# A change to a kernel

A Trainium2 kernel in Tile. Each change is traced through the code before it is run; then its result is given, and at the end why.

## The inputs

From the reference program:

~~~python
D_MODEL = 1024
BATCH = 1
SEQ = 1024
DEPTH = 1
CHUNK = 64
N_META = 16
D_MIX = D_MODEL
D_LRU = D_MIX // 2
D_ATT = D_MIX - D_LRU
N_ATT_HEADS = 4
ATT_VDIM = D_ATT // N_ATT_HEADS
ATT_QKDIM = ATT_VDIM // 2
D_QK = N_ATT_HEADS * 2 * ATT_QKDIM
ROT_DIM = ATT_QKDIM // 4
ROPE_THETA = 500000.0
N_LRU_BLOCKS = 8
LRU_BLOCK = D_LRU // N_LRU_BLOCKS
CONV_W = 4
LRU_C = 8.0
Q_BLOCK = 128
EPS = 1e-6
SUBLN_EPS = 1e-5
D_IN = 2 * D_QK + D_ATT + D_ATT + D_LRU + D_LRU
kernel_name = "hybrid_diffattn_rglru_meta_chunk_causal"
_first_inputs = setup_inputs
_narrow_inputs = setup_inputs
~~~

The reference program's inputs, by name, type and shape:

~~~text
x: float32 [1, 1024, 1024]
meta_tokens: float32 [16, 1024]
norm_w: float32 [1, 1024]
w_in: float32 [1, 1024, 3072]
conv_w: float32 [1, 4, 512]
conv_b: float32 [1, 512]
w_rgate: float32 [1, 8, 64, 64]
b_rgate: float32 [1, 512]
w_igate: float32 [1, 8, 64, 64]
b_igate: float32 [1, 512]
lru_L: float32 [1, 512]
lambda_q1: float32 [1, 64]
lambda_k1: float32 [1, 64]
lambda_q2: float32 [1, 64]
lambda_k2: float32 [1, 64]
subln_w: float32 [1, 128]
w_out: float32 [1, 1024, 1024]
final_norm_w: float32 [1024]
~~~

## The kernel

This version passes the check below. Parts that the changes do not touch are left out, as marked.

~~~python
from contextlib import ExitStack
import numpy as np
import concourse.bass as bass
import concourse.tile as tile
from concourse import mybir
from concourse._compat import with_exitstack
F32 = mybir.dt.float32
F32R = mybir.dt.float32r
F16 = mybir.dt.float16
BF16 = mybir.dt.bfloat16
AF = mybir.ActivationFunctionType
OP = mybir.AluOpType
AX = mybir.AxisListType
P = 128
NM = 16
S = 1024
T = NM + S
D = 1024
KC = D // P
NT = S // P
NH = 4
NMAP = 8
NB = 4
LAM_INIT = 0.2
EPS = 1e-6
SUBLN_EPS = 1e-5
LOG2E = 1.4426950408889634
NEG = -3.0e38
G_XL, G_GL, G_Q, G_K, G_GA, G_V = range(6)
@with_exitstack
def hybrid_layer_kernel(ctx: ExitStack, tc: tile.TileContext, xT, x, metaT, meta, w6, nwT,
                        par, wg, lamv, subw, w_out, fnw, cosT, sinT, ident, sel, bmask, out):
    nc = tc.nc
    V, A, G, PE = nc.vector, nc.scalar, nc.gpsimd, nc.tensor
    dma = nc.sync.dma_start
    const = ctx.enter_context(tc.tile_pool(name="const", bufs=1))
    big = ctx.enter_context(tc.tile_pool(name="big", bufs=1))
    dram = ctx.enter_context(tc.tile_pool(name="dram", bufs=1, space=bass.MemoryType.DRAM))
    psS = ctx.enter_context(tc.tile_pool(name="psS", bufs=2, space=bass.MemoryType.PSUM))
    psM = ctx.enter_context(tc.tile_pool(name="psM", bufs=3, space=bass.MemoryType.PSUM))
    psO = ctx.enter_context(tc.tile_pool(name="psO", bufs=1, space=bass.MemoryType.PSUM))
    ctx.enter_context(tc.manual_schedule())
    BUFS = {"X": 16, "W": 10, "raw": 6, "work": 12, "K": 4, "V": 4}
    def slot(tag, shape, dt=F32, name=None):
        return big.tile(shape, dt, tag=tag, bufs=BUFS[tag], name=name or tag)
    def cst(shape, dt=F32, name=None):
        return const.tile(shape, dt, name=name)
    def bank(shape, dt=F32, name="psm"):
        return psM.tile(shape, dt, tag="M", name=name)
    def two_banks():
        return psS.tile([P, S], F32, tag="S", name="pss")
    bg = []
    credit = [0.0]
    chains = []
    def chain(g):
        chains.append(g)
    def tick(us):
        for g in list(chains):
            if next(g, "end") == "end":
                chains.remove(g)
        credit[0] = min(credit[0] + us, 4.0)
        while bg and bg[0][0] <= credit[0]:
            c, f = bg.pop(0)
            credit[0] -= c
            if f is None:
                break
            f()
    def later(*items):
        bg.extend(items)
    def soon(*items):
        bg[0:0] = items
    CH = 1.3
    nw = cst([P, KC], name="nw")
    dma(nw, nwT)
    xs, wt = {}, {}
    f2 = {g: cst([P, KC], name=f"f2_{g}") for g in (G_Q, G_K, G_V)}
    ss = cst([P, NT + 1], name="ss")
    V.memset(ss, 1.0)
    def xk(hl, h, k):
        return xs[hl, h, k // 2][:, k % 2, :]
    def load_x(k, h):
        c = slice(h * 512, (h + 1) * 512)
        if k % 2 == 0:
            for hl in range(2):
                xs[hl, h, k // 2] = slot("X", [P, 2, 512], F32R, name="xs")
        r = slot("work", [P, 512], name="xraw")
        dma(r, xT[k * P:(k + 1) * P, c])
        hi, lo = xk(0, h, k), xk(1, h, k)
        A.activation(hi, r, AF.Copy, scale=nw[:, k:k + 1])
        V.scalar_tensor_tensor(lo, r, nw[:, k:k + 1], hi.bitcast(F32), op0=OP.mult, op1=OP.subtract)
    raws = {}
    def fetch_w(g, k):
        r = raws[g, k] = slot("raw", [P, 512], name="wraw")
        dma(r, w6[g, k * P:(k + 1) * P, :])
    def split_w(g, k):
        r = raws.pop((g, k))
        w = slot("W", [P, 2, 512], F32R, name="w")
        A.activation(w[:, 0, :], r, AF.Copy)
        if g in f2:
            A.activation(w[:, 1, :], r, AF.Square, scale=nw[:, k:k + 1], accum_out=f2[g][:, k:k + 1])
        V.tensor_tensor(w[:, 1, :], r, w[:, 0, :].bitcast(F32), op=OP.subtract)
        wt[g, k] = w
    def load_xt(t):
        n = P if t < NT else NM
        r = slot("work", [n, D], name="xt")
        dma(r, x[t * P:(t + 1) * P, :] if t < NT else meta)
        A.activation(r, r, AF.Square, accum_out=ss[:n, t:t + 1])
    def fm_step(ps, g, b, k, h):
        w = wt[g, k]
        c = slice(b * P, (b + 1) * P)
        PE.matmul(ps, w[:, 0, c], xk(0, h, k), start=(k == 0), stop=False)
        PE.matmul(ps, w[:, 0, c], xk(1, h, k), start=False, stop=False)
        PE.matmul(ps, w[:, 1, c], xk(0, h, k), start=False, stop=(k == KC - 1))
    def fm_block(g, b):
        ps = two_banks()
        for k in range(KC):
            for h in range(2):
                fm_step(ps[:, h * 512:(h + 1) * 512], g, b, k, h)
            yield ps
    def tm_step(ps, g, t, k):
        h, c = t // 4, slice(t % 4 * P, (t % 4 + 1) * P)
        w = wt[g, k]
        PE.matmul(ps, xk(0, h, k)[:, c], w[:, 0, :], start=(k == 0), stop=False)
        PE.matmul(ps, xk(1, h, k)[:, c], w[:, 0, :], start=False, stop=False)
        PE.matmul(ps, xk(0, h, k)[:, c], w[:, 1, :], start=False, stop=(k == KC - 1))
    def meta_mm(ps, g, k):
        PE.matmul(ps, xm[:, k, :], wt[g, k][:, 0, :], start=(k == 0), stop=False)
        PE.matmul(ps, xm[:, k, :], wt[g, k][:, 1, :], start=False, stop=(k == KC - 1))
    def meta_rows(ps):
        m = slot("raw", [2 * NM, 512], name="mrows")
        A.copy(m, ps)
        return m
    def meta_cols(m):
        ps = bank([P, 4, NM], name="psmc")
        for b in range(4):
            PE.matmul(ps[:, b, :], m[:, b * P:(b + 1) * P], sl[:, 0:NM], start=True, stop=True)
        mc = cst([P, 4, NM], name="mcol")
        V.tensor_copy(mc, ps)
        return mc
    def head_start(k):
        fetch_w(G_XL, k)
        split_w(G_XL, k)
        load_x(k, 0)
        load_x(k, 1)
    pxa, pxb = two_banks(), two_banks()
    px6, px7, px8 = (bank([P, 512], name="psx") for _ in range(3))
    px9 = psO.tile([P, 512], F32, tag="O", name="psx4")
# ... lines 148 to 203 left out
    rstd = cst([P, NT + 1], name="rstd")
    V.tensor_scalar(ss, ss, 1.0 / D, EPS, op0=OP.mult, op1=OP.add)
    G.tensor_tensor(rstd, ss, pw[:, :NT + 1], op=OP.pow)
    r_d = dram.tile([1, T], F32, name="r_d")
    rt = r_d.tensor
    dma(bass.AP(tensor=rt, offset=r_d.offset, ap=[[1, NM], [1, 1]]), rstd[:NM, NT:NT + 1])
    dma(bass.AP(tensor=rt, offset=r_d.offset + NM, ap=[[1, P], [P, NT]]), rstd[:, 0:NT])
    Rb = slot("V", [P, T], name="Rb")
    dma(Rb, bass.AP(tensor=rt, offset=r_d.offset, ap=[[0, P], [1, T]]))
    def last_two(b):
        for k in (KC - 2, KC - 1):
            for h in range(2):
                fm_step(halves[b][h], G_XL, b, k, h)
    XL = [slot("work", [P, T], name="XL") for _ in range(NB)]
    def xl_evac(b):
        if b < 2:
            V.tensor_tensor(XL[b][:, NM:], (pxa, pxb)[b], Rb[:, NM:], op=OP.mult)
        else:
            for h in range(2):
                s = slice(NM + h * 512, NM + (h + 1) * 512)
                V.tensor_tensor(XL[b][:, s], halves[b][h], Rb[:, s], op=OP.mult)
# ... lines 225 to 250 left out
    V.tensor_tensor(lnsw, lnsw, nlam, op=OP.max)
    V.tensor_scalar(lnsw, lnsw, float(T), 1.0, op0=OP.mult, op1=OP.add)
# ... lines 253 to 255 left out
    V.tensor_scalar(z, e, 2.0, None, op0=OP.add)
    V.reciprocal(z, z)
    V.tensor_tensor(z, z, e, op=OP.mult)
    z2 = cst([P, NB], name="spz2")
    V.tensor_tensor(z2, z, z, op=OP.mult)
# ... lines 261 to 263 left out
        V.tensor_tensor(sp4, sp4, z2, op=OP.mult)
        V.tensor_scalar(sp4, sp4, 1.0 / c, None, op0=OP.add)
    V.scalar_tensor_tensor(sp4, sp4, 2.0, z, op0=OP.mult, op1=OP.mult)
    V.scalar_tensor_tensor(sp4, nL, 0.0, sp4, op0=OP.max, op1=OP.add)
    V.tensor_scalar(sp4, sp4, 4.0, None, op0=OP.mult)
    wgr = slot("V", [P, NB, 2, P], name="wgr")
    dma(wgr, wg)
    cosR = slot("K", [P, T], name="cosR")
    dma(cosR, cosT)
    sinR = slot("K", [P, T], name="sinR")
# ... lines 274 to 280 left out
    def xl_meta():
        mc = meta_cols(mrx)
        for b in range(NB):
            V.tensor_tensor(XL[b][:, 0:NM], mc[:, b, :], Rb[:, 0:NM], op=OP.mult)
    sc = cst([P, 3], name="sc")
    isc = cst([P, 3], name="isc")
    def f16_scale(g):
        j = {G_Q: 0, G_K: 1, G_V: 2}[g]
        ps = bank([P, KC], name="psf")
        PE.matmul(ps, ones, f2[g], start=True, stop=True)
        f = cst([P, 1], name=f"f{g}")
        V.tensor_reduce(f, ps, axis=AX.X, op=OP.add)
        V.tensor_scalar(f, f, 2.0 ** -80, 2.0 ** -20, op0=OP.max, op1=OP.mult)
        G.tensor_tensor(sc[:, j:j + 1], f, pw[:, 0:1], op=OP.pow)
        V.reciprocal(isc[:, j:j + 1], sc[:, j:j + 1])
    lru_d = dram.tile([P, NB, 2, S], F32R, name="lru_d")
    L = [{} for _ in range(NB)]
    def lru_conv(b):
        xx = XL[b]
        def init():
            c = L[b]["c"] = slot("work", [P, T], name="xc")
            A.activation(c, xx, AF.Identity, scale=pr[:, b, 3:4], bias=pr[:, b, 4:5])
        def tap(j):
            c, o = L[b]["c"], 3 - j
            V.scalar_tensor_tensor(c[:, o:], xx[:, :T - o], pr[:, b, j:j + 1], c[:, o:],
                                   op0=OP.mult, op1=OP.add)
        later((0, init), (1.2, lambda: tap(2)), (1.2, lambda: tap(1)), (1.2, lambda: tap(0)))
    def lru_split(b):
        def hi():
            L[b]["ch"] = slot("K", [P, S], F32R, name="xch")
            L[b]["cl"] = slot("K", [P, S], F32R, name="xcl")
            A.copy(L[b]["ch"], L[b]["c"][:, NM:])
        def lo():
            V.tensor_tensor(L[b]["cl"], L[b]["c"][:, NM:], L[b]["ch"].bitcast(F32), op=OP.subtract)
        later((0, hi), (1.15, lo))
    def lru_gates(b):
        def gate(j, h):
            ch, cl = L[b]["ch"], L[b]["cl"]
            if h == 0:
                L[b]["ti"[j]] = slot("work", [P, T], name=f"gate{j}")
            r, bias = L[b]["ti"[j]], pr[:, b, 5 + j:6 + j]
            if h == 2:
                ps = bank([P, NM], name="psgm")
                PE.matmul(ps, wgr[:, b, j, :], L[b]["c"][:, 0:NM], start=True, stop=True)
                A.activation(r[:, 0:NM], ps, AF.Sigmoid, bias=bias)
                return
            ps = bank([P, 512], name="psg")
            s = slice(h * 512, (h + 1) * 512)
            PE.matmul(ps, wgh[:, b, j, :], ch[:, s], start=True, stop=False)
            PE.matmul(ps, wgh[:, b, j, :], cl[:, s], start=False, stop=False)
            PE.matmul(ps, wgl[:, b, j, :], ch[:, s], start=False, stop=True)
            A.activation(r[:, NM + h * 512:NM + (h + 1) * 512], ps, AF.Sigmoid, bias=bias)
        def tanh():
            t = L[b]["t"]
            A.activation(t, t, AF.Tanh, scale=sp4[:, b:b + 1])
            a = L[b]["a"] = slot("work", [P, T], name="a")
            A.activation(a, t, AF.Identity, bias=1.0)
        for j in range(2):
            for h in range(3):
                later((0, lambda j=j, h=h: gate(j, h)), (0, None))
        later((0, tanh))
    def lru_decay(b):
        def rec(q):
            s = slice(q * 208, (q + 1) * 208)
            V.reciprocal(L[b]["a"][:, s], L[b]["a"][:, s])
        def ic():
            V.tensor_tensor(L[b]["i"], L[b]["i"], L[b]["c"], op=OP.mult)
        later(*[(1.35, lambda q=q: rec(q)) for q in range(5)], (1.15, ic))
    def lru_scan(b):
        def root():
            A.activation(L[b]["t"], L[b]["t"], AF.Sqrt, scale=2.0 ** 116, bias=e16)
        def mult():
            t = L[b]["t"]
            V.scalar_tensor_tensor(t, t, 2.0 ** -57, L[b]["a"], op0=OP.mult, op1=OP.mult)
            A.activation(L[b]["a"], L[b]["a"], AF.Identity, scale=2.0, bias=mone)
        def drive():
            t, i = L[b]["t"], L[b]["i"]
            V.tensor_tensor(t[:, 1:], t[:, 1:], i[:, 1:], op=OP.mult)
            V.tensor_copy(t[:, 0:1], i[:, 0:1])
        def scan():
            V.tensor_tensor_scan(L[b]["i"], L[b]["a"], L[b]["t"], 0.0, op0=OP.mult, op1=OP.add)
        return [(0, root), (1.2, mult), (1.2, drive), (1.15, scan)]
    def gl_evac(b, ps):
        def scale():
            g = L[b]["g"] = slot("work", [P, S], name="gl")
            V.tensor_tensor(g, ps, Rb[:, NM:], op=OP.mult)
            sg = L[b]["s"] = slot("work", [P, S], name="gls")
            A.activation(sg, g, AF.Sigmoid)
        def silu():
            V.tensor_tensor(L[b]["g"], L[b]["g"], L[b]["s"], op=OP.mult)
        return [(1.13, scale)], [(1.13, silu)]
    def lru_out(b):
        def mul():
            g = L[b]["g"]
            V.tensor_tensor(g, g, L[b]["i"][:, NM:], op=OP.mult)
            yh = L[b]["yh"] = slot("work", [P, S], F32R, name="yh")
            A.copy(yh, g)
            nc.gpsimd.dma_start(lru_d[:, b, 0, :], yh)
        def lo():
            yl = slot("work", [P, S], F32R, name="yl")
            V.tensor_tensor(yl, L[b]["g"], L[b]["yh"].bitcast(F32), op=OP.subtract)
            nc.gpsimd.dma_start(lru_d[:, b, 1, :], yl)
        later((1.13, mul), (1.13, lo))
    qk_d = {G_Q: dram.tile([NMAP, P, S], F16, name="q_d"), G_K: dram.tile([NMAP, P, T], F16, name="k_d")}
    def qk_evac(g, b, ps):
        n0 = NM if g == G_Q else 0
        n = T - n0
        j = 0 if g == G_Q else 1
        d = qk_d[g]
        B = {}
        def rope0():
            B["f"], B["tmp"] = slot("work", [P, n], name="qk"), slot("work", [P, n], name="ropet")
            V.tensor_tensor(B["f"][:, NM - n0:], ps, cosR[:, NM:], op=OP.mult)
        def rope1(a):
            o, i = slice(a, a + 64), slice(64 - a, 128 - a)
            V.tensor_tensor(B["tmp"][o, NM - n0:], ps[i], sinR[i, NM:], op=OP.mult)
        def rope2():
            f, tmp = B["f"], B["tmp"]
            if g == G_K:
                m = kst["mc"]
                V.tensor_tensor(f[:, 0:NM], m[:, 0, :], cosR[:, 0:NM], op=OP.mult)
                for a in (0, 64):
                    o, i = slice(a, a + 64), slice(64 - a, 128 - a)
                    V.tensor_tensor(tmp[o, 0:NM], m[i, 0, :], sinR[i, 0:NM], op=OP.mult)
            V.tensor_tensor(f, f, tmp, op=OP.add)
        def scale():
            f = B["f"] = slot("work", [P, n], name="qk")
            V.tensor_tensor(f[:, NM - n0:], ps, Rb[:, NM:], op=OP.mult)
            if g == G_K:
                V.tensor_tensor(f[:, 0:NM], kst["mc"][:, b, :], Rb[:, 0:NM], op=OP.mult)
        def store(hl, o):
            if b == 0:
                for half in range(2):
                    nc.gpsimd.dma_start(d[:, hl * 64 + half * 8:hl * 64 + half * 8 + 8, :],
                                        o[half * 64:(half + 1) * 64, :])
            else:
                r0 = hl * 64 + 16 * b
                nc.gpsimd.dma_start(d[:, r0:r0 + 16, :], o)
        def hi():
            h = B["h"] = slot("work", [P, n], F16, name="f16h")
            A.activation(h, B["f"], AF.Copy, scale=sc[:, j:j + 1])
            store(0, h)
        def lo():
            o = slot("work", [P, n], F16, name="f16l")
            V.scalar_tensor_tensor(o, B["f"], sc[:, j:j + 1], B["h"], op0=OP.mult, op1=OP.subtract)
            store(1, o)
        if b == 0:
            first = [(1.15, rope0), (1.15, lambda: rope1(0)), (1.15, lambda: rope1(64))]
            if g == G_K:
                first += [(0, None), (0.2, k_meta)]
            first.append((1.15, rope2))
        else:
            first = [(1.15, scale)]
        return first + [(0, hi), (1.2, lo)]
    kst = {}
    def k_meta():
        ps = bank([P, 4, NM], name="psmc")
        m = kst["rows"]
        for b in range(4):
            PE.matmul(ps[:, b, :], m[:, b * P:(b + 1) * P], sl[:, 0:NM], start=True, stop=True)
        kst["mc"] = cst([P, 4, NM], name="mcol")
        V.tensor_copy(kst["mc"], ps)
    def tables():
        V.tensor_tensor(cosR, cosR, Rb, op=OP.mult)
        V.tensor_tensor(sinR, sinR, Rb, op=OP.mult)
    def gate_weights():
        nonlocal wgh, wgl
        wgh = slot("V", [P, NB, 2, P], F32R, name="wgh")
        wgl = slot("V", [P, NB, 2, P], F32R, name="wgl")
        A.copy(wgh, wgr)
        V.tensor_tensor(wgl, wgr, wgh.bitcast(F32), op=OP.subtract)
        V.tensor_copy(idh, idf)
    def masks():
        V.memset(mask, 0.0)
        V.memset(mask[0:64, T - 64:], NEG)
    def run_group(g, nxt, evac):
        plan = {}
        for k in range(KC):
            at = 16 + 5 + 2 * k if k < 2 else 24 + k - 2
            plan.setdefault(at, []).append((0.6, lambda k=k: split_w(nxt, k)))
            plan.setdefault(at - 5, []).append((0, lambda k=k: fetch_w(nxt, k)))
        n = 0
        for b in range(4):
            for ps in fm_block(g, b):
                soon(*plan.get(n, []))
                n += 1
                tick(CH)
            evac(b, ps)
    wgh = wgl = None
    later((0.6, xl_meta), (2.3, tables), (1.15, gate_weights))
    lru_conv(0)
    lru_split(0)
    lru_conv(1)
    lru_gates(0)
    later((0.6, masks))
    lru_split(1)
    lru_conv(2)
# ... lines 478 to 481 left out
    lru_decay(1)
    later(*lru_scan(0))
    later(*lru_scan(1))
    def k_evac(b, ps):
        if b == 0:
            f16_scale(G_K)
            psm = bank([2 * NM, 512], name="psmr")
            for k in range(KC):
                meta_mm(psm, G_K, k)
            kst["rows"] = meta_rows(psm)
        soon(*qk_evac(G_K, b, ps))
    run_group(G_K, G_GL, k_evac)
    def g_evac(b, ps):
        first, second = gl_evac(b, ps)
        soon(*first)
        bg[min(len(bg), 3):min(len(bg), 3)] = second
        if b == 0:
            lru_out(0)
            lru_gates(2)
            lru_split(3)
        if b == 1:
            lru_out(1)
            lru_decay(2)
            lru_gates(3)
            later(*lru_scan(2))
        if b == 2:
            lru_out(2)
            lru_decay(3)
            later(*lru_scan(3))
        if b == 3:
            lru_out(3)
    run_group(G_GL, G_Q, g_evac)
    def q_evac(b, ps):
        if b == 0:
            f16_scale(G_Q)
        soon(*qk_evac(G_Q, b, ps))
    run_group(G_Q, G_V, q_evac)
    K = []
    def load_k():
        for m in range(0, NMAP, 2):
            kt = slot("K", [P, 2, T], F16, name="kst")
            dma(kt, qk_d[G_K][m:m + 2].rearrange("m p t -> p m t"))
            K.extend([kt[:, 0, :], kt[:, 1, :]])
    esc = cst([P, 1], name="esc")
    nesc = cst([P, 1], name="nesc")
    rsv = cst([P, NT + 1], name="rsv")
    vt = {}
    def v_tile(t):
        ps = bank([P, 512], name="psv")
        for k in range(KC):
            tm_step(ps, G_V, t, k)
            if k % 2 and k < KC - 1:
                yield
        if t // 2 not in vt:
            vt[t // 2] = slot("V", [P, 2, 2, 512], F16, name="v")
        d = vt[t // 2]
        A.activation(d[:, t % 2, 0, :], ps, AF.Copy, scale=rsv[:, t:t + 1])
        V.scalar_tensor_tensor(d[:, t % 2, 1, :], ps, rsv[:, t:t + 1], d[:, t % 2, 0, :],
                               op0=OP.mult, op1=OP.subtract)
        yield
    ga_d = dram.tile([NT, P, 512], F32, name="ga_d")
    def ga_tile(t):
        ps = bank([P, 512], name="psga")
        for k in range(KC):
            tm_step(ps, G_GA, t, k)
            if k % 2 and k < KC - 1:
                yield
        g = slot("raw", [P, 512], name="ga")
        A.activation(g, ps, AF.Copy, scale=rstd[:, t:t + 1])
        nc.gpsimd.dma_start(ga_d[t], g)
        ga_done.append(t)
        yield
    gates = {}
    ga_done = []
    def silu_gates(ts):
        while len(ga_done) < NT:
            yield
        gs = []
        for t in ts:
            g = slot("W", [P, 2, NH, P], name="gate")
            dma(g, ga_d[t - 1:t + 1].rearrange("t p (h d) -> p t h d", h=NH))
            gs.append(g)
        for _ in range(4):
            yield
        sgs = []
        for g in gs:
            sg = slot("W", [P, 2, NH, P], name="gsig")
            A.activation(sg, g, AF.Sigmoid)
            sgs.append(sg)
        yield
        for t, g, sg in zip(ts, gs, sgs):
            V.tensor_tensor(g, g, sg, op=OP.mult)
            gates[t], gates[t - 1] = g[:, 1], g[:, 0]
    vm = cst([P, 2, 512], F16, name="vm")
    def v_meta():
        ps = bank([2 * NM, 512], name="psmr")
        for k in range(KC):
            meta_mm(ps, G_V, k)
            if k % 4 == 3:
                yield
        m = meta_rows(ps)
        bm = slot("raw", [P, 512], name="bm")
        dma(bm, bmask)
        yield
        yield
        yield
        ps1 = bank([P, 1], name="psvr")
        PE.matmul(ps1, sl[0:NM, :], rsv[0:NM, NT:NT + 1], start=True, stop=True)
        rr = cst([P, 1], name="rr")
        V.tensor_copy(rr, ps1)
        ps = bank([P, 512], name="psvm")
        PE.matmul(ps, sl, m, start=True, stop=True)
        V.scalar_tensor_tensor(bm, ps, rr, bm, op0=OP.mult, op1=OP.mult)
        V.tensor_copy(vm[:, 0, :], bm)
        V.tensor_tensor(vm[:, 1, :], bm, vm[:, 0, :], op=OP.subtract)
        yield
    QT = {}
    def load_q(i):
        q = slot("work", [P, 2, NMAP, P], F16, name="qt")
        c = slice(i * P, (i + 1) * P)
        d = qk_d[G_Q]
        dma(q[:, 0], d[:, :, c].rearrange("m p t -> p m t"))
        dma(q[0:64, 1], d[:, 64:128, c].rearrange("m p t -> p m t"))
        dma(q[64:128, 1], d[:, 0:64, c].rearrange("m p t -> p m t"))
        QT[i] = q
    st = {}
    order = [(i, h) for i in range(NT - 1, -1, -1) for h in range(NH)]
    def begin(i):
        n = NM + P * (i + 1)
        d = st[i] = dict(n=n, k0=NM if n > 1024 else 0,
                         sm=cst([P, 2, NH], name=f"sums{i}"), mx=cst([P, 2, NH], name=f"mx{i}"),
                         rec=cst([P, 2, NH], name=f"rec{i}"),
                         wm=const.tile([P, 2, NH, NM], F16, tag="wm", bufs=3, name="wm"),
# ... lines 615 to 629 left out
        ps = two_banks()
# ... lines 631 to 636 left out
        V.tensor_tensor_reduce(out=e[:, k0:n], in0=ps[:, 0:n - k0], in1=mask[:, T - n + k0:],
                               op0=OP.add, op1=OP.max, scale=1.0, scalar=NEG, accum_out=mx)
# ... lines 639 to 641 left out
        V.tensor_scalar(mx, mx, nesc, lnsw, op0=OP.mult, op1=OP.add)
        A.activation(e[:, 0:n], e[:, 0:n], AF.Exp, scale=esc, bias=mx, accum_out=d["sm"][:, a, h:h + 1])
        d["e"][h, a] = e
    def combine(i, h):
        d = st[i]
        n = d["n"]
        e0, e1 = d["e"][h, 0], d["e"][h, 1]
        V.reciprocal(d["rec"][:, :, h], d["sm"][:, :, h])
        rat = d["mx"][:, 1, h:h + 1]
        V.scalar_tensor_tensor(rat, d["rec"][:, 1, h:h + 1], nlam, d["sm"][:, 0, h:h + 1],
                               op0=OP.mult, op1=OP.mult)
        V.scalar_tensor_tensor(e0[:, 0:n], e1[:, 0:n], rat, e0[:, 0:n], op0=OP.mult, op1=OP.add)
    def halve(i, h):
        d = st[i]
        n, e0 = d["n"], d["e"][h, 0]
        w = slot("work", [P, 2, T], F16, name="w16")
        V.tensor_copy(w[:, 0, 0:n], e0[:, 0:n])
        V.tensor_tensor(w[:, 1, 0:n], e0[:, 0:n], w[:, 0, 0:n], op=OP.subtract)
        G.tensor_copy(d["wm"][:, :, h, :], w[:, :, 0:NM])
        d["w"][h] = w
    def transposes(i, h, hl):
        d = st[i]
        w, nb = d["w"][h], i + 1
        if hl == 0:
            d["wT"][h] = slot("work", [P, 2, NT, P], F16, name="wT")
        pt = bank([P, 1024], F16, name="pt")
        for b in range(nb):
            PE.transpose(pt[:, b * P:(b + 1) * P], w[:, hl, NM + b * P:NM + (b + 1) * P], idh)
        A.copy(d["wT"][h][:, hl].rearrange("p b q -> p (b q)")[:, 0:nb * P], pt[:, 0:nb * P])
    def weighted(i, h):
        d = st[i]
        nb = i + 1
        if h == 0:
            d["O"] = psO.tile([P, 512], F32, tag="O", name="O")
        O, wT = d["O"], d["wT"][h]
        c = slice(h * P, (h + 1) * P)
        for b in range(nb):
            v = vt[b // 2]
            PE.matmul(O[:, c], wT[:, 0, b, :], v[:, b % 2, 0, c], start=(b == 0 and h == 0), stop=False)
            PE.matmul(O[:, c], wT[:, 0, b, :], v[:, b % 2, 1, c], start=False, stop=False)
            PE.matmul(O[:, c], wT[:, 1, b, :], v[:, b % 2, 0, c], start=False, stop=False)
    def meta_t(i):
        d = st[i]
        pt = bank([P, P], F16, name="ptm")
        PE.transpose(pt, d["wm"].rearrange("p a h k -> p (a h k)"), idh)
        d["mT"] = const.tile([P, P], F16, tag="mT", bufs=2, name="mT")
        A.copy(d["mT"], pt)
    def meta_weighted(i):
        d = st[i]
        O, mT = d["O"], d["mT"]
        PE.matmul(O, mT, vm[:, 0, :], start=False, stop=False)
        PE.matmul(O, mT, vm[:, 1, :], start=False, stop=True)
    def finish(i):
        d = st[i]
        O = d["O"]
        r0 = d["rec"][:, 0, :]
        V.tensor_scalar(r0, r0, isc[:, 2:3], None, op0=OP.mult)
        o = slot("raw", [P, NH, P], name="o")
        A.copy(o.rearrange("p h d -> p (h d)"), O)
        yield
        so = d["sm"][:, 0, :]
        sq = const.tile([P, P], BF16, tag="sq", bufs=1, name="sq")
        for h in range(NH):
            A.activation(sq, o[:, h, :], AF.Square, scale=r0[:, h:h + 1], accum_out=so[:, h:h + 1])
        yield
        yield
        V.tensor_scalar(so, so, 1.0 / P, SUBLN_EPS, op0=OP.mult, op1=OP.add)
        G.tensor_tensor(so, so, pw[:, 0:NH], op=OP.pow)
        yield
        while i not in gates:
            yield
        g = gates[i]
        V.tensor_tensor(r0, r0, so, op=OP.mult)
        for h in range(NH):
            V.scalar_tensor_tensor(o[:, h, :], o[:, h, :], r0[:, h:h + 1], g[:, h, :],
                                   op0=OP.mult, op1=OP.mult)
        while len(wo) < KC or len(in_proj) >= 2:
            yield
        in_proj.append(i)
        proj_loads(i)
        yield
        pa = bank([P, NH, P], name="pa")
        for h in range(NH):
            PE.transpose(pa[:, h, :], o[:, h, :], idf)
        at = slot("W", [P, 2, NH, P], F32R, name="at")
        A.copy(at[:, 0], pa)
        V.tensor_tensor(at[:, 1], pa, at[:, 0].bitcast(F32), op=OP.subtract)
        d["at"] = at
        yield
        fill.append(out_proj(i))
    wo = {}
    def load_wo(ks, need):
        while len(ga_done) < need:
            yield
        for k in ks:
            r = slot("W", [P, D], name="woraw")
            dma(r, w_out[k * P:(k + 1) * P, :])
            yield
            yield
            h = slot("X", [P, D], F32R, name="woh")
            l = slot("X", [P, D], F32R, name="wol")
            wo[k] = (h, l)
            if k < NH:
                A.activation(h, r, AF.Copy, scale=sw8)
                yield
                V.scalar_tensor_tensor(l, r, sw8, h.bitcast(F32), op0=OP.mult, op1=OP.subtract)
            else:
                A.copy(h, r)
                yield
                V.tensor_tensor(l, r, h.bitcast(F32), op=OP.subtract)
    fn = []
    in_proj = []
    s2 = cst([P, NT, 2], name="s2")
    V.memset(s2, 0.0)
    def proj_loads(i):
        d = st[i]
        d["lr"] = slot("W", [P, NB, 2, P], F32R, name="lr")
        nc.gpsimd.dma_start(d["lr"], lru_d[:, :, :, i * P:(i + 1) * P])
        d["xr"] = slot("W", [P, D], name="xres")
        dma(d["xr"], x[i * P:(i + 1) * P, :])
    def out_proj(i):
        d = st[i]
        at, lr, xr = d["at"], d["lr"], d["xr"]
        for hf in range(2):
            s = slice(hf * 512, (hf + 1) * 512)
            ps = bank([P, 512], name="pso")
            for n, k in enumerate(list(range(NH, KC)) + list(range(NH))):
                if k < NH:
                    lh, ll = at[:, 0, k, :], at[:, 1, k, :]
                else:
                    lh, ll = lr[:, k - NH, 0, :], lr[:, k - NH, 1, :]
                wh, wl = wo[k]
                PE.matmul(ps, lh, wh[:, s], start=(n == 0), stop=False)
                PE.matmul(ps, ll, wh[:, s], start=False, stop=False)
                PE.matmul(ps, lh, wl[:, s], start=False, stop=(n == KC - 1))
                if n % 2 and n < KC - 1:
                    yield
            V.tensor_tensor(xr[:, s], xr[:, s], ps, op=OP.add)
            A.activation(ps, xr[:, s], AF.Square, accum_out=s2[:, i, hf:hf + 1])
            if hf == 0:
                yield
        chain(final_norm(i))
        yield
    def final_norm(i):
        xr, t = st[i]["xr"], s2[:, i, 0:1]
        V.tensor_tensor(t, t, s2[:, i, 1:2], op=OP.add)
        V.tensor_scalar(t, t, 1.0 / D, EPS, op0=OP.mult, op1=OP.add)
        G.tensor_tensor(t, t, pw[:, 0:1], op=OP.pow)
        yield
        for hf in range(2):
            s = slice(hf * 512, (hf + 1) * 512)
            V.scalar_tensor_tensor(xr[:, s], xr[:, s], t, fn[hf], op0=OP.mult, op1=OP.mult)
        yield
        dma(out[i * P:(i + 1) * P, :], xr)
        in_proj.remove(i)
    fill = []
    def run_fill(n):
        while n > 0 and fill:
            try:
                next(fill[0])
                tick(CH)
                n -= 1
            except StopIteration:
                fill.pop(0)
    def scales():
        f16_scale(G_V)
        V.tensor_tensor(esc, isc[:, 0:1], isc[:, 1:2], op=OP.mult)
        V.tensor_scalar(esc, esc, 0.125, None, op0=OP.mult)
        V.tensor_scalar(nesc, esc, -1.0, None, op0=OP.mult)
        V.tensor_scalar(rsv, rstd, sc[:, 2:3], None, op0=OP.mult)
    def ga_split(k):
        split_w(G_GA, k)
        if k < 6:
            fetch_w(G_GA, k + 2)
    def last_v(t):
        fetch_w(G_GA, 0)
        fetch_w(G_GA, 1)
        n = 0
        for _ in v_tile(t):
            yield
            for k in (2 * n, 2 * n + 1):
                soon((0.6, lambda k=k: ga_split(k)))
            n += 1
    for t in range(NT - 1):
        fill.append(v_tile(t))
    fill.append(v_meta())
    fill.append(last_v(NT - 1))
    for t in range(NT - 1, -1, -1):
        fill.append(ga_tile(t))
    run_fill(2)
    load_k()
    run_fill(1)
    scales()
    load_q(NT - 1)
    run_fill(9)
    NS = len(order)
    PF = [8, 8, 9] + [5] * 5 + [4] * 3 + [3] * 40
    PROJ = 11
    for s in range(NS + 4):
        n = PF[s]
        f1, f2_, f3 = (n + 2) // 3, (n + 1) // 3, n // 3
        cur = order[s] if s < NS else None
        com = order[s - 1] if 0 <= s - 1 < NS else None
        tra = order[s - 2] if 0 <= s - 2 < NS else None
        wei = order[s - 3] if 0 <= s - 3 < NS else None
        if s == PROJ - 3:
            chain(load_wo((4, 5, 6, 7), 4))
        if s == PROJ - 1:
            chain(silu_gates((7, 5)))
        if s == PROJ:
            chain(load_wo((0, 2), NT))
            chain(load_wo((1, 3), NT))
            for hf in range(2):
                fn.append(slot("raw", [P, 512], name="fn"))
                dma(fn[hf], bass.AP(tensor=fnw.tensor, offset=fnw.offset + hf * 512, ap=[[0, P], [1, 512]]))
        if s == PROJ + 8:
            chain(silu_gates((3, 1)))
        if cur:
            i, h = cur
            if h == 0:
                begin(i)
            scores(i, h, 0)
            if h == 0 and i > 0:
                load_q(i - 1)
        run_fill(f1)
        if tra:
            transposes(*tra, 0)
# ... lines 869 to 890 left out
_INS = ["xT", "x", "metaT", "meta", "w6", "nwT", "par", "wg", "lamv", "subw", "w_out", "fnw",
# ... lines 892 to 925 left out
def kernel(**inputs):
# ... lines 927 to 931 left out
    for name in _INS:
        a = np.ascontiguousarray(arrs[name])
        arrays[f"in_{name}_dram"] = a
        args.append(nc.dram_tensor(f"in_{name}_dram", a.shape, mybir.dt.from_np(a.dtype),
                                   kind="ExternalInput").ap())
    args.append(nc.dram_tensor("out_0_dram", (S, D), F32, kind="ExternalOutput").ap())
# ... lines 938 to 942 left out
~~~

## The check

Each version is built for the chip and then run in the instruction-level simulator with its race detector on. The run must end, and the outputs must be finite and agree with the reference within bounds. A version can fail by a data race, a semaphore race, a deadlock, NaN or inf, wrong values, a read of memory that it has not written, or a refusal by the build. The simulator fills memory that was never written with NaN and refuses most reads of bytes that still belong to an earlier tile. Tile gives a tile its slot at its first write; tiles of one tag take their slots in the order in which the code first writes them, while other ready work may be reordered; a deadlock over slots is found when the kernel is built.

## Change 1, to the kernel above

~~~diff
--- before.py
+++ after.py
@@ -56,8 +56,11 @@
         chains.append(g)
     def tick(us):
         for g in list(chains):
-            if next(g, "end") == "end":
+            c = next(g, "end")
+            if c == "end":
                 chains.remove(g)
+            else:
+                credit[0] -= c or 0
         credit[0] = min(credit[0] + us, 4.0)
         while bg and bg[0][0] <= credit[0]:
             c, f = bg.pop(0)
@@ -92,14 +95,18 @@
     def fetch_w(g, k):
         r = raws[g, k] = slot("raw", [P, 512], name="wraw")
         dma(r, w6[g, k * P:(k + 1) * P, :])
-    def split_w(g, k):
+    def split_steps(g, k):
         r = raws.pop((g, k))
-        w = slot("W", [P, 2, 512], F32R, name="w")
+        w = wt[g, k] = slot("W", [P, 2, 512], F32R, name="w")
         A.activation(w[:, 0, :], r, AF.Copy)
         if g in f2:
             A.activation(w[:, 1, :], r, AF.Square, scale=nw[:, k:k + 1], accum_out=f2[g][:, k:k + 1])
+        yield 0
         V.tensor_tensor(w[:, 1, :], r, w[:, 0, :].bitcast(F32), op=OP.subtract)
-        wt[g, k] = w
+        yield 0.6
+    def split_w(g, k):
+        for _ in split_steps(g, k):
+            pass
     def load_xt(t):
         n = P if t < NT else NM
         r = slot("work", [n, D], name="xt")
@@ -312,7 +319,7 @@
             A.copy(L[b]["ch"], L[b]["c"][:, NM:])
         def lo():
             V.tensor_tensor(L[b]["cl"], L[b]["c"][:, NM:], L[b]["ch"].bitcast(F32), op=OP.subtract)
-        later((0, hi), (1.15, lo))
+        later((0, hi), (0, None), (1.15, lo))
     def lru_gates(b):
         def gate(j, h):
             ch, cl = L[b]["ch"], L[b]["cl"]
@@ -361,53 +368,58 @@
             V.tensor_tensor_scan(L[b]["i"], L[b]["a"], L[b]["t"], 0.0, op0=OP.mult, op1=OP.add)
         return [(0, root), (1.2, mult), (1.2, drive), (1.15, scan)]
     def gl_evac(b, ps):
-        def scale():
-            g = L[b]["g"] = slot("work", [P, S], name="gl")
-            V.tensor_tensor(g, ps, Rb[:, NM:], op=OP.mult)
-            sg = L[b]["s"] = slot("work", [P, S], name="gls")
-            A.activation(sg, g, AF.Sigmoid)
-        def silu():
-            V.tensor_tensor(L[b]["g"], L[b]["g"], L[b]["s"], op=OP.mult)
-        return [(1.13, scale)], [(1.13, silu)]
+        g = L[b]["g"] = slot("work", [P, S], name="gl")
+        V.tensor_tensor(g, ps, Rb[:, NM:], op=OP.mult)
+        sg = slot("work", [P, S], name="gls")
+        A.activation(sg, g, AF.Sigmoid)
+        yield 1.15
+        yield 0
+        V.tensor_tensor(g, g, sg, op=OP.mult)
+        yield 1.15
     def lru_out(b):
-        def mul():
+        def steps():
             g = L[b]["g"]
             V.tensor_tensor(g, g, L[b]["i"][:, NM:], op=OP.mult)
-            yh = L[b]["yh"] = slot("work", [P, S], F32R, name="yh")
+            yh = slot("work", [P, S], F32R, name="yh")
             A.copy(yh, g)
             nc.gpsimd.dma_start(lru_d[:, b, 0, :], yh)
-        def lo():
+            yield 1.15
+            yield 0
             yl = slot("work", [P, S], F32R, name="yl")
-            V.tensor_tensor(yl, L[b]["g"], L[b]["yh"].bitcast(F32), op=OP.subtract)
+            V.tensor_tensor(yl, g, yh.bitcast(F32), op=OP.subtract)
             nc.gpsimd.dma_start(lru_d[:, b, 1, :], yl)
-        later((1.13, mul), (1.13, lo))
+            yield 1.15
+        later((0, lambda: chain(steps())))
     qk_d = {G_Q: dram.tile([NMAP, P, S], F16, name="q_d"), G_K: dram.tile([NMAP, P, T], F16, name="k_d")}
     def qk_evac(g, b, ps):
         n0 = NM if g == G_Q else 0
         n = T - n0
         j = 0 if g == G_Q else 1
         d = qk_d[g]
-        B = {}
-        def rope0():
-            B["f"], B["tmp"] = slot("work", [P, n], name="qk"), slot("work", [P, n], name="ropet")
-            V.tensor_tensor(B["f"][:, NM - n0:], ps, cosR[:, NM:], op=OP.mult)
-        def rope1(a):
-            o, i = slice(a, a + 64), slice(64 - a, 128 - a)
-            V.tensor_tensor(B["tmp"][o, NM - n0:], ps[i], sinR[i, NM:], op=OP.mult)
-        def rope2():
-            f, tmp = B["f"], B["tmp"]
+        f = slot("work", [P, n], name="qk")
+        if b == 0:
+            tmp = slot("work", [P, n], name="ropet")
+            V.tensor_tensor(f[:, NM - n0:], ps, cosR[:, NM:], op=OP.mult)
+            yield 1.15
+            for a in (0, 64):
+                o, i = slice(a, a + 64), slice(64 - a, 128 - a)
+                V.tensor_tensor(tmp[o, NM - n0:], ps[i], sinR[i, NM:], op=OP.mult)
+                yield 1.15
             if g == G_K:
+                k_meta()
                 m = kst["mc"]
                 V.tensor_tensor(f[:, 0:NM], m[:, 0, :], cosR[:, 0:NM], op=OP.mult)
                 for a in (0, 64):
                     o, i = slice(a, a + 64), slice(64 - a, 128 - a)
                     V.tensor_tensor(tmp[o, 0:NM], m[i, 0, :], sinR[i, 0:NM], op=OP.mult)
             V.tensor_tensor(f, f, tmp, op=OP.add)
-        def scale():
-            f = B["f"] = slot("work", [P, n], name="qk")
+        else:
             V.tensor_tensor(f[:, NM - n0:], ps, Rb[:, NM:], op=OP.mult)
             if g == G_K:
                 V.tensor_tensor(f[:, 0:NM], kst["mc"][:, b, :], Rb[:, 0:NM], op=OP.mult)
+        h = slot("work", [P, n], F16, name="f16h")
+        A.activation(h, f, AF.Copy, scale=sc[:, j:j + 1])
+        yield 1.3
         def store(hl, o):
             if b == 0:
                 for half in range(2):
@@ -416,22 +428,12 @@
             else:
                 r0 = hl * 64 + 16 * b
                 nc.gpsimd.dma_start(d[:, r0:r0 + 16, :], o)
-        def hi():
-            h = B["h"] = slot("work", [P, n], F16, name="f16h")
-            A.activation(h, B["f"], AF.Copy, scale=sc[:, j:j + 1])
-            store(0, h)
-        def lo():
-            o = slot("work", [P, n], F16, name="f16l")
-            V.scalar_tensor_tensor(o, B["f"], sc[:, j:j + 1], B["h"], op0=OP.mult, op1=OP.subtract)
-            store(1, o)
-        if b == 0:
-            first = [(1.15, rope0), (1.15, lambda: rope1(0)), (1.15, lambda: rope1(64))]
-            if g == G_K:
-                first += [(0, None), (0.2, k_meta)]
-            first.append((1.15, rope2))
-        else:
-            first = [(1.15, scale)]
-        return first + [(0, hi), (1.2, lo)]
+        store(0, h)
+        yield 0
+        l = slot("work", [P, n], F16, name="f16l")
+        V.scalar_tensor_tensor(l, f, sc[:, j:j + 1], h, op0=OP.mult, op1=OP.subtract)
+        store(1, l)
+        yield 1.25
     kst = {}
     def k_meta():
         ps = bank([P, 4, NM], name="psmc")
@@ -453,16 +455,23 @@
     def masks():
         V.memset(mask, 0.0)
         V.memset(mask[0:64, T - 64:], NEG)
-    def run_group(g, nxt, evac):
+    def pair_block(g, p):
+        ps = two_banks()
+        for k in range(KC):
+            for t in range(2):
+                tm_step(ps[:, t * 512:(t + 1) * 512], g, 2 * p + t, k)
+            yield ps
+    def run_group(g, nxt, evac, block=fm_block):
         plan = {}
         for k in range(KC):
             at = 16 + 5 + 2 * k if k < 2 else 24 + k - 2
-            plan.setdefault(at, []).append((0.6, lambda k=k: split_w(nxt, k)))
-            plan.setdefault(at - 5, []).append((0, lambda k=k: fetch_w(nxt, k)))
+            plan.setdefault(at, []).append(lambda k=k: chain(split_steps(nxt, k)))
+            plan.setdefault(at - 5, []).append(lambda k=k: fetch_w(nxt, k))
         n = 0
         for b in range(4):
-            for ps in fm_block(g, b):
-                soon(*plan.get(n, []))
+            for ps in block(g, b):
+                for f in plan.get(n, []):
+                    f()
                 n += 1
                 tick(CH)
             evac(b, ps)
@@ -489,12 +498,10 @@
             for k in range(KC):
                 meta_mm(psm, G_K, k)
             kst["rows"] = meta_rows(psm)
-        soon(*qk_evac(G_K, b, ps))
+        chain(qk_evac(G_K, b, ps))
     run_group(G_K, G_GL, k_evac)
     def g_evac(b, ps):
-        first, second = gl_evac(b, ps)
-        soon(*first)
-        bg[min(len(bg), 3):min(len(bg), 3)] = second
+        chain(gl_evac(b, ps))
         if b == 0:
             lru_out(0)
             lru_gates(2)
@@ -514,8 +521,22 @@
     def q_evac(b, ps):
         if b == 0:
             f16_scale(G_Q)
-        soon(*qk_evac(G_Q, b, ps))
-    run_group(G_Q, G_V, q_evac)
+        chain(qk_evac(G_Q, b, ps))
+    run_group(G_Q, G_GA, q_evac)
+    ga_d = dram.tile([NT, P, 512], F32, name="ga_d")
+    def ga_evac(p, ps):
+        def steps():
+            sig = slot("work", [P, 2, 512], name="gsig")
+            for t in (2 * p, 2 * p + 1):
+                x2 = ps[:, t % 2 * 512:(t % 2 + 1) * 512]
+                sg = sig[:, t % 2, :]
+                A.activation(sg, x2, AF.Sigmoid, scale=rstd[:, t:t + 1])
+                yield 0
+                V.scalar_tensor_tensor(sg, x2, rstd[:, t:t + 1], sg, op0=OP.mult, op1=OP.mult)
+                dma(ga_d[t], sg)
+                yield 0.65
+        chain(steps())
+    run_group(G_GA, G_V, ga_evac, pair_block)
     K = []
     def load_k():
         for m in range(0, NMAP, 2):
@@ -526,52 +547,23 @@
     nesc = cst([P, 1], name="nesc")
     rsv = cst([P, NT + 1], name="rsv")
     vt = {}
+    def v_evac(t, ps):
+        if t // 2 not in vt:
+            vt[t // 2] = slot("V", [P, 2, 2, 512], F16, name="v")
+        d = vt[t // 2]
+        A.activation(d[:, t % 2, 0, :], ps, AF.Copy, scale=rsv[:, t:t + 1])
+        V.scalar_tensor_tensor(d[:, t % 2, 1, :], ps, rsv[:, t:t + 1], d[:, t % 2, 0, :],
+                               op0=OP.mult, op1=OP.subtract)
     def v_tile(t):
         ps = bank([P, 512], name="psv")
         for k in range(KC):
             tm_step(ps, G_V, t, k)
             if k % 2 and k < KC - 1:
                 yield
-        if t // 2 not in vt:
-            vt[t // 2] = slot("V", [P, 2, 2, 512], F16, name="v")
-        d = vt[t // 2]
-        A.activation(d[:, t % 2, 0, :], ps, AF.Copy, scale=rsv[:, t:t + 1])
-        V.scalar_tensor_tensor(d[:, t % 2, 1, :], ps, rsv[:, t:t + 1], d[:, t % 2, 0, :],
-                               op0=OP.mult, op1=OP.subtract)
-        yield
-    ga_d = dram.tile([NT, P, 512], F32, name="ga_d")
-    def ga_tile(t):
-        ps = bank([P, 512], name="psga")
-        for k in range(KC):
-            tm_step(ps, G_GA, t, k)
-            if k % 2 and k < KC - 1:
-                yield
-        g = slot("raw", [P, 512], name="ga")
-        A.activation(g, ps, AF.Copy, scale=rstd[:, t:t + 1])
-        nc.gpsimd.dma_start(ga_d[t], g)
-        ga_done.append(t)
-        yield
-    gates = {}
-    ga_done = []
-    def silu_gates(ts):
-        while len(ga_done) < NT:
-            yield
-        gs = []
-        for t in ts:
-            g = slot("W", [P, 2, NH, P], name="gate")
-            dma(g, ga_d[t - 1:t + 1].rearrange("t p (h d) -> p t h d", h=NH))
-            gs.append(g)
-        for _ in range(4):
-            yield
-        sgs = []
-        for g in gs:
-            sg = slot("W", [P, 2, NH, P], name="gsig")
-            A.activation(sg, g, AF.Sigmoid)
-            sgs.append(sg)
-        yield
-        for t, g, sg in zip(ts, gs, sgs):
-            V.tensor_tensor(g, g, sg, op=OP.mult)
-            gates[t], gates[t - 1] = g[:, 1], g[:, 0]
+        v_evac(t, ps)
+        v_done.append(t)
+        yield
+    v_done = []
     vm = cst([P, 2, 512], F16, name="vm")
     def v_meta():
         ps = bank([2 * NM, 512], name="psmr")
@@ -696,6 +688,8 @@
         O = d["O"]
         r0 = d["rec"][:, 0, :]
         V.tensor_scalar(r0, r0, isc[:, 2:3], None, op0=OP.mult)
+        g = slot("raw", [P, NH, P], name="gate")
+        dma(g, ga_d[i].rearrange("p (h d) -> p h d", h=NH))
         o = slot("raw", [P, NH, P], name="o")
         A.copy(o.rearrange("p h d -> p (h d)"), O)
         yield
@@ -708,18 +702,18 @@
         V.tensor_scalar(so, so, 1.0 / P, SUBLN_EPS, op0=OP.mult, op1=OP.add)
         G.tensor_tensor(so, so, pw[:, 0:NH], op=OP.pow)
         yield
-        while i not in gates:
-            yield
-        g = gates[i]
+        yield
         V.tensor_tensor(r0, r0, so, op=OP.mult)
         for h in range(NH):
             V.scalar_tensor_tensor(o[:, h, :], o[:, h, :], r0[:, h:h + 1], g[:, h, :],
                                    op0=OP.mult, op1=OP.mult)
-        while len(wo) < KC or len(in_proj) >= 2:
+        yield
+        yield
+        while i not in res_done or len(in_proj) >= 3:
             yield
         in_proj.append(i)
-        proj_loads(i)
-        yield
+        d["xr"] = slot("W", [P, D], name="res")
+        dma(d["xr"], res_d[i])
         pa = bank([P, NH, P], name="pa")
         for h in range(NH):
             PE.transpose(pa[:, h, :], o[:, h, :], idf)
@@ -728,14 +722,13 @@
         V.tensor_tensor(at[:, 1], pa, at[:, 0].bitcast(F32), op=OP.subtract)
         d["at"] = at
         yield
-        fill.append(out_proj(i))
+        fill.append(out_att(i))
     wo = {}
-    def load_wo(ks, need):
-        while len(ga_done) < need:
-            yield
+    def load_wo(ks):
         for k in ks:
             r = slot("W", [P, D], name="woraw")
             dma(r, w_out[k * P:(k + 1) * P, :])
+            yield
             yield
             yield
             h = slot("X", [P, D], F32R, name="woh")
@@ -748,54 +741,69 @@
             else:
                 A.copy(h, r)
                 yield
-                V.tensor_tensor(l, r, h.bitcast(F32), op=OP.subtract)
+                G.tensor_tensor(l, r, h.bitcast(F32), op=OP.subtract)
     fn = []
     in_proj = []
+    res_done = []
     s2 = cst([P, NT, 2], name="s2")
     V.memset(s2, 0.0)
-    def proj_loads(i):
-        d = st[i]
-        d["lr"] = slot("W", [P, NB, 2, P], F32R, name="lr")
-        nc.gpsimd.dma_start(d["lr"], lru_d[:, :, :, i * P:(i + 1) * P])
-        d["xr"] = slot("W", [P, D], name="xres")
-        dma(d["xr"], x[i * P:(i + 1) * P, :])
-    def out_proj(i):
-        d = st[i]
-        at, lr, xr = d["at"], d["lr"], d["xr"]
+    res_d = dram.tile([NT, P, D], F32, name="res_d")
+    lr, xr = {}, {}
+    def lru_loads(t):
+        lr[t] = slot("W", [P, NB, 2, P], F32R, name="lr")
+        nc.gpsimd.dma_start(lr[t], lru_d[:, :, :, t * P:(t + 1) * P])
+        xr[t] = slot("W", [P, D], name="xres")
+        dma(xr[t], x[t * P:(t + 1) * P, :])
+    def half_product(ps, lhs, ks, s):
+        for n, k in enumerate(ks):
+            lh, ll = lhs(k)
+            wh, wl = wo[k]
+            PE.matmul(ps, lh, wh[:, s], start=(n == 0), stop=False)
+            PE.matmul(ps, ll, wh[:, s], start=False, stop=False)
+            PE.matmul(ps, lh, wl[:, s], start=False, stop=(n == 3))
+            if n == 1:
+                yield
+    def out_lru(t):
+        r, l = xr[t], lr[t]
+        if t > 0:
+            lru_loads(t - 1)
         for hf in range(2):
             s = slice(hf * 512, (hf + 1) * 512)
-            ps = bank([P, 512], name="pso")
-            for n, k in enumerate(list(range(NH, KC)) + list(range(NH))):
-                if k < NH:
-                    lh, ll = at[:, 0, k, :], at[:, 1, k, :]
-                else:
-                    lh, ll = lr[:, k - NH, 0, :], lr[:, k - NH, 1, :]
-                wh, wl = wo[k]
-                PE.matmul(ps, lh, wh[:, s], start=(n == 0), stop=False)
-                PE.matmul(ps, ll, wh[:, s], start=False, stop=False)
-                PE.matmul(ps, lh, wl[:, s], start=False, stop=(n == KC - 1))
-                if n % 2 and n < KC - 1:
-                    yield
-            V.tensor_tensor(xr[:, s], xr[:, s], ps, op=OP.add)
-            A.activation(ps, xr[:, s], AF.Square, accum_out=s2[:, i, hf:hf + 1])
-            if hf == 0:
-                yield
-        chain(final_norm(i))
-        yield
+            ps = bank([P, 512], name="psol")
+            yield from half_product(ps, lambda k: (l[:, k - NH, 0, :], l[:, k - NH, 1, :]), range(NH, KC), s)
+            V.tensor_tensor(r[:, s], r[:, s], ps, op=OP.add)
+            yield
+        dma(res_d[t], r)
+        res_done.append(t)
+    def out_att(i):
+        d = st[i]
+        at, r = d["at"], d["xr"]
+        for hf in range(2):
+            s = slice(hf * 512, (hf + 1) * 512)
+            ps = bank([P, 512], name="psoa")
+            yield from half_product(ps, lambda k: (at[:, 0, k, :], at[:, 1, k, :]), range(NH), s)
+            V.tensor_tensor(r[:, s], r[:, s], ps, op=OP.add)
+            A.activation(ps, r[:, s], AF.Square, accum_out=s2[:, i, hf:hf + 1])
+            if hf == 1:
+                chain(final_norm(i))
+            yield
     def final_norm(i):
-        xr, t = st[i]["xr"], s2[:, i, 0:1]
+        r, t = st[i]["xr"], s2[:, i, 0:1]
+        yield
         V.tensor_tensor(t, t, s2[:, i, 1:2], op=OP.add)
         V.tensor_scalar(t, t, 1.0 / D, EPS, op0=OP.mult, op1=OP.add)
         G.tensor_tensor(t, t, pw[:, 0:1], op=OP.pow)
         yield
         for hf in range(2):
             s = slice(hf * 512, (hf + 1) * 512)
-            V.scalar_tensor_tensor(xr[:, s], xr[:, s], t, fn[hf], op0=OP.mult, op1=OP.mult)
-        yield
-        dma(out[i * P:(i + 1) * P, :], xr)
+            V.scalar_tensor_tensor(r[:, s], r[:, s], t, fn[hf], op0=OP.mult, op1=OP.mult)
+        yield
+        dma(out[i * P:(i + 1) * P, :], r)
         in_proj.remove(i)
     fill = []
     def run_fill(n):
+        if not fill:
+            tick(CH)
         while n > 0 and fill:
             try:
                 next(fill[0])
@@ -809,34 +817,31 @@
         V.tensor_scalar(esc, esc, 0.125, None, op0=OP.mult)
         V.tensor_scalar(nesc, esc, -1.0, None, op0=OP.mult)
         V.tensor_scalar(rsv, rstd, sc[:, 2:3], None, op0=OP.mult)
-    def ga_split(k):
-        split_w(G_GA, k)
-        if k < 6:
-            fetch_w(G_GA, k + 2)
-    def last_v(t):
-        fetch_w(G_GA, 0)
-        fetch_w(G_GA, 1)
-        n = 0
-        for _ in v_tile(t):
-            yield
-            for k in (2 * n, 2 * n + 1):
-                soon((0.6, lambda k=k: ga_split(k)))
-            n += 1
-    for t in range(NT - 1):
+    def wo_rest():
+        lru_loads(NT - 1)
+        yield
+        chain(load_wo((0, 2)))
+        chain(load_wo((1, 3)))
+        for hf in range(2):
+            fn.append(slot("raw", [P, 512], name="fn"))
+            dma(fn[hf], bass.AP(tensor=fnw.tensor, offset=fnw.offset + hf * 512, ap=[[0, P], [1, 512]]))
+    load_k()
+    load_q(NT - 1)
+    scales()
+    for p in range(2):
+        for ps in pair_block(G_V, p):
+            tick(CH)
+        v_evac(2 * p, ps[:, 0:512])
+        v_evac(2 * p + 1, ps[:, 512:])
+    chain(load_wo((4, 5, 6, 7)))
+    for t in range(4, NT):
         fill.append(v_tile(t))
     fill.append(v_meta())
-    fill.append(last_v(NT - 1))
+    fill.append(wo_rest())
     for t in range(NT - 1, -1, -1):
-        fill.append(ga_tile(t))
-    run_fill(2)
-    load_k()
-    run_fill(1)
-    scales()
-    load_q(NT - 1)
-    run_fill(9)
+        fill.append(out_lru(t))
     NS = len(order)
-    PF = [8, 8, 9] + [5] * 5 + [4] * 3 + [3] * 40
-    PROJ = 11
+    PF = [5, 5, 5] + [4] * 9 + [3] * 4 + [2] * 40
     for s in range(NS + 4):
         n = PF[s]
         f1, f2_, f3 = (n + 2) // 3, (n + 1) // 3, n // 3
@@ -844,18 +849,6 @@
         com = order[s - 1] if 0 <= s - 1 < NS else None
         tra = order[s - 2] if 0 <= s - 2 < NS else None
         wei = order[s - 3] if 0 <= s - 3 < NS else None
-        if s == PROJ - 3:
-            chain(load_wo((4, 5, 6, 7), 4))
-        if s == PROJ - 1:
-            chain(silu_gates((7, 5)))
-        if s == PROJ:
-            chain(load_wo((0, 2), NT))
-            chain(load_wo((1, 3), NT))
-            for hf in range(2):
-                fn.append(slot("raw", [P, 512], name="fn"))
-                dma(fn[hf], bass.AP(tensor=fnw.tensor, offset=fnw.offset + hf * 512, ap=[[0, P], [1, 512]]))
-        if s == PROJ + 8:
-            chain(silu_gates((3, 1)))
         if cur:
             i, h = cur
             if h == 0:
~~~

### Trace

1. Diff in order:
- `tick`: a chain's yielded cost is charged to `credit`.
- `split_w` becomes `split_steps`: tags raw and W, in two ticks.
- `lru_split`: a `(0, None)` break is added.
- `gl_evac`, `lru_out`, `qk_evac`: now chains over tag work, with psS reads.
- `pair_block`: a psS tile of two banks with two token tiles. `run_group` fetches and chains directly.
- `ga_evac`: sigmoid and gate from PSUM into work, then `ga_d`.
- `v_evac`: split off. `ga_tile` and `silu_gates` go.
- `finish`: gate in raw, residual in W from `res_d`.
- `load_wo`: one more yield, and a subtract on GpSimd.
- `out_lru`, `out_att`, `res_d` replace `out_proj`.
- The V prologue, fill order and PF are new.

2. `tick`: a plain `yield` gives None, and `c or 0` makes it 0. Credit may go negative, and then `bg` starves for some ticks. It recovers by 1.3 per tick. The later steps check each deadline on `bg`.

3. Raw slots (6) in `run_group`. Fetches of k=0..7 come at n=16,18,19,20,21,22,23,24, splits of k=0,1,2 at 21,23,24. A split started at n=23 does its ACT copy in tick 23 and its subtract in tick 24. At n=24 the fetch of k=7 is written before tick 24, so raws 1..7 are open: seven tiles for six slots. Is that a cycle? The eighth fetch waits on the sync queue for `V.tensor_tensor(w[:, 1, :], r, ...)` of k=1. That subtract needs only ACT's work of split k=1, already written; its W tile is the second spare. Nothing on the vector or scalar queue before it needs fetch 7. The DMA stalls for a moment, and other ready work goes on. No cycle closes.

4. W slots (10): eight tiles of the running group, two spares for k=0,1. The k=2 split at n=24 follows block 3's step k=0, the last reader of `wt[g, 0]`; k=3 at 25 follows step 1. For `pair_block` n=24 is p=3, k=0, with the same relation. The k=7 split starts at n=29 and subtracts in tick 30, before the next group reads it. Setting `wt[g, k]` early is harmless there, and `head_start` still drains the generator.

5. psS (2 tiles). `qk_evac` b=0 reads `ps` in its first three ticks; `ga_evac` reads in four. The slot is next written two blocks later, after eight ticks. GA p=3 is read during V p=0, and its slot returns at V p=1. Each half of `pair_block` is 512 fp32, one bank, with its own `start=(k == 0)`, so neither group clears the other's bits; the Trainium skill's PSUM page makes the clearing one bank wide.

6. Does `tables` precede the K rope? `xl_meta` 0.6 and `tables` 2.3 run by about tick 3; the K chain starts after eight. `k_meta` runs in the b=0 chain from `kst["rows"]`, set before it, and `kst["mc"]` exists before b=1.

7. Can `lru_out` multiply before the silu in `gl_evac`? If its chain began one tick after `gl_evac`, `yh` would copy a `g` without the silu factor. The queue decides. K gives 32 × 1.3 = 41.6, less about 6 + 5.1 + 4.8 for chains and splits, against more than 32 of printed items plus the unseen lines 478 to 481. `lru_out(0)` sits behind `lru_decay(1)` (7.9) and two scans (7.1), both queued late, and eight more ticks of GL pass before it is even appended. Even with the unseen lines at zero cost the margin would have to be read from them; four lines with a decay of block 0, gates of block 1 and conv of block 3, which later code needs, add over 10. The silu falls on the third tick after the evacuation. For b=1 the six gate breaks of `lru_gates(2)` stand ahead, for b=2 `lru_decay(2)`, for b=3 `lru_decay(3)`. Order holds.

8. Is `bg` drained before `lru_d` is read and V/K slots are taken? After GL roughly 20 units remain; Q leaves about 16 for them; GA leaves about 29. So the last `lru_out` and gates are issued in the early ticks of GA. `load_k`, `vt` and `lru_loads` come after GA. Rb's last read, Q b=3, is there too.

9. Work slots (12). `qk_evac` opens f and tmp, then f, h, l: three at most, as before. The LRU side holds about nine or ten at its peak in K, depending on lines 478 to 481, which are left out. Exact peak timing cannot be formed; this is the thinnest count. A wait here becomes a cycle only if the release, or something that it needs, sits behind the waiting write. `gl_evac` adds two at a time when eight to ten are held. `gsig` is 4096 bytes against 4160, and comes when LRU tiles are leaving.

10. `ga_evac`: ACT reads PSUM into SBUF; the vector op has one PSUM tensor input and `sg` in SBUF, legal by the Trainium skill's PSUM page. x·sigmoid(x) with x = ps·rstd equals the old gate. `ga_d[t]` is written for every t before any `finish`.

11. `load_wo`: X has 16 slots. `xs` for h=0 are last read in V p=0,1 (t=0..3), so k=4..7 take those eight; k=0..3 start after `v_tile(7)` has finished h=1. The four-tick steps end k=7 at tick 17; `out_lru` starts at tick 24 (16 + 6 + 1 earlier). The GpSimd subtract has SBUF operands only.

12. Fill counts: PF sums to 15 after s=2, and f1 at s=3 is 2, so the 16th step, `v_evac(7)`, precedes `transposes` of s=3 and the weighted product, whose call is unseen but follows. `vm` is complete by step 22, before `meta_weighted`. `out_lru` takes 32 steps and ends near s=13.

13. W late: `out_lru` holds four, two `woraw` until about tick 32, each `finish` two. At s=9 it is 4 + 2, near s=12 it is 4 + 4; after s=13 only `finish` pairs, at most 3 × 2. Raw: two `fn`, and `g`, `o` per `finish`, two at once allowed. `finish` needs some eight ticks, as many as four s-steps give. `in_proj` falls when `out_att` reaches `final_norm`, so it moves. `wo`, `fn` and `res_done` all precede their reads.

14. psM (3): one fill generator holds a bank over yields; `pt`, `pa`, `psf` are consumed at once.

15. Weighing: no certain fault is found. The riskiest access is the eighth raw fetch, closed by the k=1 subtract that depends on no later DMA; next is the work-slot peak, partly unseen. The forecast is a pass, with a slot deadlock as the main alternative.

Verdict before the run: it passes the check (chance of passing: 70 in 100).

### Result

The version passed the check.

## Why change 1 passed

A near version deadlocked:

~~~text
DeadlockException: Deadlock detected!
Tile gsig_1907 (needed by I-1908, InstActivation from kernel.py::532) is waiting for a slot of tag 'raw' of pool 'big' (bufs=6); all of that tag's slots are held by wraw_1854, wraw_1864, wraw_1872, wraw_1883, wraw_1892, wraw_1904.
If the tiles on a line above must be live at the same time, raise bufs= for their tag or give some of them another tag.
  line 930, in kernel: with tile.TileContext(nc) as tc:
~~~

From that version to this one:

~~~diff
--- before.py
+++ after.py
@@ -527,7 +527,8 @@
     def ga_evac(p, ps):
         def steps():
+            sig = slot("work", [P, 2, 512], name="gsig")
             for t in (2 * p, 2 * p + 1):
                 x2 = ps[:, t % 2 * 512:(t % 2 + 1) * 512]
-                sg = slot("raw", [P, 512], name="gsig")
+                sg = sig[:, t % 2, :]
                 A.activation(sg, x2, AF.Sigmoid, scale=rstd[:, t:t + 1])
                 yield 0
~~~

The place most easily broken is the first write of the gate's sigmoid in `ga_evac`, beside the weight prefetch. Across the third GA block (n=16 to 23) and the first step of the last (n=24) the fetches of k=0 to 7 come at n=16, 18, 19, 20, 21, 22, 23, 24, and the splits of k=0, 1, 2 at 21, 23, 24.

In tick 24 the chains run in the order split k=1 (its subtract), `ga_evac(2)`, split k=2. So when the sigmoid is issued, k=2 to 7 hold all six "raw" slots.

In the near version, `sg = slot("raw", [P, 512], name="gsig")` wanted a seventh. Its ACT instruction would wait for a slot, while the next release needs the ACT copy of split k=2, which is written later for the same engine. The message names `gsig_1907`, an `InstActivation`, and six `wraw` holders, which fits that count; that they are k=2 to 7 is likely, since it prints no k.

Here `sig = slot("work", [P, 2, 512], name="gsig")` takes a slot of another tag with 12, so the sigmoid never waits on a weight. The eighth fetch still waits, but only for the k=1 subtract, which is written just after it for another engine and needs only ACT's work of split k=1, already written. The rule comes from the code's order and the message: under `manual_schedule()`, a slot wait must not stand, on its own engine, ahead of an instruction that its release needs.

On a chip. No chip run of this version is shown, and a pass in the simulator leaves that open.

The trace in hindsight. The forecast was right. Step 3 decided most: seven tiles for six slots, closed by the k=1 subtract; recounted, this holds. It did not ask what another "raw" writer on ACT would meet in that tick, and step 9 checked `gsig` only for size and for LRU tiles leaving, not for the tag that keeps it off the weights.

No step that decides the result is false. Step 8 is wrong in one detail: `lru_gates(3)` is queued ahead of `lru_scan(2)`, `lru_decay(3)` and `lru_scan(3)`, 15 units before the last `lru_out`, so by the step's own figures of 20 and 16 the last gates are issued in Q, not in GA; its conclusion stands. Recounted and correct: 25.7 units of K credit against 32.75 printed in step 7, tick 17 and step 24 in step 11, 32 `out_lru` steps in step 12.

Steps 7, 8 and 9 rested partly on left-out lines; the weighted call of step 12 is unseen too, while `transposes(*tra, 0)` is printed after `run_fill(f1)`. The pass settles the work-slot peak and the `lru_out` order for this build.

To carry over. When an evacuation is moved beside a weight prefetch, count the tag's open tiles at its first write, in chain order, and check that nothing the next release needs is written later on the engine that would wait.
